# A change to a kernel

A Trainium2 kernel in Tile for eight cores. Each change is traced through the code before it is run; then its result is given, and at the end why.

## The inputs

From the reference program:

~~~python
D_MODEL = 2048
BATCH = 1
SEQ = 512
DEPTH = 1
HEAD_DIM = 128
GDN_HEADS = 8
GDN_WIDTH = GDN_HEADS * HEAD_DIM
GDN_CONV = 4
GDN_CHUNK = 64
MOBA_HEADS = 8
MOBA_WIDTH = MOBA_HEADS * HEAD_DIM
MOBA_BLOCK = 256
MOBA_TOPK = 3
MOBA_QCHUNK = 32
ROPE_THETA = 10000.0
EPS = 1e-6
N_BRANCH = 2
SPLIT_SIZES = [3 * GDN_WIDTH, GDN_WIDTH, GDN_HEADS, GDN_HEADS,
               3 * MOBA_WIDTH, MOBA_WIDTH, N_BRANCH * D_MODEL]
SPLIT_POINTS = [int(s) for s in np.cumsum(SPLIT_SIZES)[:-1]]
IN_COLS = int(sum(SPLIT_SIZES))
kernel_name = "hybrid_gdn_moba_gated_merge"
_drawn_inputs = setup_float32
def setup_float32(seed: int = 0) -> dict:
    key = jax.random.key(0)
    ks = jax.random.split(key, 14)
    f32 = jnp.float32
    x = jax.random.normal(ks[0], (BATCH, SEQ, D_MODEL), f32)
    norm_w = 1.0 + 0.02 * jax.random.normal(ks[1], (DEPTH, D_MODEL), f32)
    w_in = jax.random.normal(ks[2], (DEPTH, D_MODEL, IN_COLS), f32) * D_MODEL ** -0.5
    gdn_conv_w = jax.random.normal(ks[3], (DEPTH, GDN_CONV, 3 * GDN_WIDTH), f32) * GDN_CONV ** -0.5
    gdn_a_log = jnp.log(jax.random.uniform(ks[4], (DEPTH, GDN_HEADS), f32, 1.0, 16.0))
    dt = jnp.exp(jax.random.uniform(ks[5], (DEPTH, GDN_HEADS), f32, np.log(1e-3), np.log(1e-1)))
    gdn_dt_bias = dt + jnp.log(-jnp.expm1(-dt))
    gdn_norm_w = 1.0 + 0.02 * jax.random.normal(ks[6], (DEPTH, HEAD_DIM), f32)
    moba_q_norm_w = 1.0 + 0.02 * jax.random.normal(ks[7], (DEPTH, HEAD_DIM), f32)
    moba_k_norm_w = 1.0 + 0.02 * jax.random.normal(ks[8], (DEPTH, HEAD_DIM), f32)
    w_out_gdn = jax.random.normal(ks[9], (DEPTH, GDN_WIDTH, D_MODEL), f32) * GDN_WIDTH ** -0.5
    w_out_moba = jax.random.normal(ks[10], (DEPTH, MOBA_WIDTH, D_MODEL), f32) * MOBA_WIDTH ** -0.5
    w_o = jax.random.normal(ks[11], (DEPTH, D_MODEL, D_MODEL), f32) * D_MODEL ** -0.5
    return {"x": x, "norm_w": norm_w, "w_in": w_in, "gdn_conv_w": gdn_conv_w,
            "gdn_a_log": gdn_a_log, "gdn_dt_bias": gdn_dt_bias, "gdn_norm_w": gdn_norm_w,
            "moba_q_norm_w": moba_q_norm_w, "moba_k_norm_w": moba_k_norm_w,
            "w_out_gdn": w_out_gdn, "w_out_moba": w_out_moba, "w_o": w_o}
def setup_float32(seed=0):
    import zlib
    import numpy as np
    out = dict(_drawn_inputs(seed))
    spreads = {}
    factors = {'norm_w': 5.157, 'gdn_norm_w': 8.0, 'moba_q_norm_w': 8.0, 'moba_k_norm_w': 8.0}
    for name, (base, spread) in spreads.items():
        noise = np.random.default_rng([zlib.crc32(name.encode()), seed]).standard_normal(out[name].shape)
        drawn = base * np.exp(spread * noise) if base else spread * noise
        out[name] = __import__('jax').numpy.asarray(drawn.astype(out[name].dtype))
    for name, factor in factors.items():
        out[name] = (out[name] * factor).astype(out[name].dtype)
    return out
def setup_inputs():
    return {k: jnp.asarray(v).astype(jnp.bfloat16) for k, v in setup_float32(0).items()}
~~~

## The kernel

This version passes the check below. Parts that the changes do not touch are left out, as marked.

~~~python
import numpy as np
import ml_dtypes
from collections import deque
import concourse.bass as bass
from concourse import mybir
from concourse.libnrt import PhysicalAddress, get_dma_mask_from_physical, logical_to_physical_core_id
BF = mybir.dt.bfloat16
F32 = mybir.dt.float32
F32R = mybir.dt.float32r
ACT = mybir.ActivationFunctionType
OP = mybir.AluOpType
EPS = 1e-6
T = 512
C_GQ, C_GK, C_GV, C_GZ, C_GB = 0, 1024, 2048, 3072, 4096
C_MQ, C_MK, C_MV, C_MZ, C_GG, C_GM = 4112, 5136, 6160, 7184, 8208, 10256
LEVELS = (1, 2, 4, 8, 16, 32, 64)
def input_shard_spec():
    return {"x": (None, ("core_a", "core_b", "hbm"), None)}
def _tables():
    bf = ml_dtypes.bfloat16
    i = np.arange(128)
    upper = i[:, None] <= i[None, :]
# ... lines 23 to 48 left out
def kernel(tc, ins, outs):
# ... lines 50 to 54 left out
    V, S, G, PE = nc.vector, nc.scalar, nc.gpsimd, nc.tensor
    with tc.tile_pool(name="sb", bufs=1) as sb, \
         tc.tile_pool(name="tmp", bufs=1) as tmp, \
         tc.tile_pool(name="tmp2", bufs=2) as tmp2, \
         tc.tile_pool(name="wp", bufs=8) as wp, \
         tc.tile_pool(name="ctp", bufs=3) as ctp, \
         tc.tile_pool(name="pj", bufs=2, space=bass.MemoryType.PSUM) as pj, \
         tc.tile_pool(name="pg", bufs=3, space=bass.MemoryType.PSUM) as pg, \
         tc.tile_pool(name="pm", bufs=3, space=bass.MemoryType.PSUM) as pm:
        def st(name, shape, dt=BF):
            return sb.tile(shape, dt, name=name)
        recs = []
        def rec(tag, t):
            if recs:
                recs[0](tag, t)
            return t
        def small_ps(shape, dt=F32, pool=None):
            pool = pool or pm
            tag = "pm" if pool is pm else "pg"
            t = pool.tile([128, 512 if dt == F32 else 1024], dt, name="sm", tag=tag)
            rec(tag, t)
            v = t[:, 0:int(np.prod(shape))]
            return v if len(shape) == 1 else v.rearrange("p (a b) -> p a b", a=shape[0])
        ea = st("ea", [128, 8, T])
# ... lines 79 to 85 left out
        ET = mybir.EngineType
# ... lines 87 to 93 left out
        KS = [(8 * h + 2 * j + c, j, 2 * c + h) for j in range(4) for c in range(2) for h in range(2)]
        def hk(j, kk, a=None):
            v = hTs[j][:].rearrange("p r (k t) -> p r k t", k=4)[:, :, kk, :]
            return v if a is None else v[:, 2 * a:2 * a + 2, :]
        def wt_(name):
            return wp.tile([128, 2048], BF, name=name, tag="w")
        def load_w(t, ks, col, n):
            nc.sync.dma_start(out=t,
                              in_=w[ks[0] * 128:ks[1] * 128, bass.ds(pid * n + col, n)].rearrange("(k p) c -> p k c", p=128))
        def wtile(name, col):
            t = wt_(name)[:].rearrange("p (k c) -> p k c", c=128)
            load_w(t, (0, 16), col, 128)
            return t
# ... lines 107 to 130 left out
        wps = pj.tile([128, T], F32, name="wps", tag="pj")
# ... lines 132 to 146 left out
        tps = [pg.tile([128, 4, 128], BF, name="tp", tag="pg") for i in range(2)]
# ... lines 148 to 181 left out
        abp = pg.tile([128, T], F32, name="abp", tag="pg")
        psgk = pj.tile([128, T], F32, name="psgk", tag="pj")
        ps_g1 = [pm.tile([128, T], F32, name=f"psg1{ct}", tag="pm") for ct in range(2)]
        th1 = st("th1", [128, 2, 2, 256])
        def g1mm(ct, n):
            k, j, kk = KS[n]
            PE.matmul(ps_g1[ct][:], wg1[k // 8][:, k % 8, ct * 128:(ct + 1) * 128], hk(j, kk), start=(n == G1[0]), stop=(n == G1[15]))
# ... lines 189 to 200 left out
        def table(name, shape, dt=BF):
            t = st(name, shape, dt)
            nc.sync.dma_start(out=t[:].bitcast(F32) if dt == F32R else t[:], in_=tab[name][tuple(slice(None) for _ in shape)])
            return t
# ... lines 205 to 208 left out
        vecs2 = st("vecs2", [3, 128])
# ... lines 210 to 230 left out
        def colslab(name, src):
            t = wt_(name)[:].rearrange("p (k c) -> p k c", c=256)
            nc.sync.dma_start(out=t, in_=src[:, bass.ds(pid * 256, 256)].rearrange("(k p) c -> p k c", p=128))
            return t
# ... lines 235 to 247 left out
        clk = [0.0]
        ev = {}
        R = {}
        streams = []
        fillers = deque()
        avail, lastuse, rings = {}, {}, {}
        busy = {"V": [], "S": [], "G": []}
        def key(a):
            return (a if isinstance(a, bass.AP) else a[:]).tensor.name
        def place(eng, t, cost):
            prev = 0.0
            for i, (b, e) in enumerate(busy[eng]):
                t0 = max(prev, t)
                if b - t0 >= cost:
                    busy[eng].insert(i, (t0, t0 + cost))
                    return t0 + cost
                prev = max(prev, e)
            t0 = max(prev, t)
            busy[eng].append((t0, t0 + cost))
            return t0 + cost
        class Model:
            def __init__(self, eng, name):
                self.eng, self.name = eng, name
            def __getattr__(self, op):
                fn = getattr(self.eng, op)
                def call(*args, **kw):
                    aps = [a for a in list(args) + list(kw.values()) if isinstance(a, bass.AP)]
                    n = max(int(np.prod(a.shape[1:])) for a in aps)
                    o = args[0]
                    wide = any(a.space == bass.MemoryType.PSUM or a.dtype != BF for a in aps if int(np.prod(a.shape[1:])) > 16)
                    if self.name == "V":
                        c = 0.07 + n * (0.00104 if wide or op == "scalar_tensor_tensor" else 0.00052)
                    elif self.name == "S":
                        c = 0.1 + n * 0.00084 + (1.3 if ACT.Softplus in args else 0.0)
                    else:
                        c = 0.16 + 0.2 * n if kw.get("op") == OP.pow else 0.05 + n * 0.0022
                    t = clk[0]
                    for a in aps:
                        if a is not o:
                            t = max(t, avail.get(key(a), 0.0))
                    end = place(self.name, t + 0.1, c)
                    for a in aps:
                        lastuse[key(a)] = max(lastuse.get(key(a), 0.0), end)
                    avail[key(o)] = max(avail.get(key(o), 0.0), end + 0.1)
                    return fn(*args, **kw)
                return call
        V, S, G = Model(nc.vector, "V"), Model(nc.scalar, "S"), Model(nc.gpsimd, "G")
        def slot_free(pool):
            ring = rings.get(pool, [])
            n = 2 if pool == "pj" else 3
            return lastuse.get(ring[-n], 0.0) if len(ring) >= n else 0.0
        def note(pool, t):
            rings.setdefault(pool, []).append(key(t))
            return t
        recs.append(note)
        def pe(out_, ops, cost):
            for a in ops:
                clk[0] = max(clk[0], avail.get(key(a), 0.0))
            clk[0] += cost
            avail[key(out_)] = clk[0] + 0.1
            lastuse[key(out_)] = max(lastuse.get(key(out_), 0.0), clk[0])
        def mm(out_, lhsT, rhs, start, stop, n, passes=1):
            PE.matmul(out_, lhsT, rhs, start=start, stop=stop)
            pe(out_, (lhsT, rhs), max(n, 48) * passes * 0.263 / 512)
        def tr(out_, in_):
            PE.transpose(out_, in_, eye[:])
            pe(out_, (in_,), 0.066)
        def need(*tiles, slot=None):
            return ("need", [key(t) for t in tiles], slot)
        def fire(name, lat=0.0):
            ev[name] = clk[0] + lat
        def ready(r):
            if isinstance(r, tuple) and r[0] == "need":
                return max([avail.get(k, 0.0) + 0.1 for k in r[1]] + [slot_free(r[2]) + 0.1 if r[2] else 0.0])
            if isinstance(r, tuple):
                return max(ev.get(n, 1e9) for n in r)
            return r
        def spawn(gen, high=False):
            streams.append([0.0, gen, high])
        def step(s):
# ... lines 328 to 334 left out
            except StopIteration:
                streams.remove(s)
        def run():
            while streams or fillers:
                s = next((s for s in streams if ready(s[0]) <= clk[0]), None)
                if s is not None:
                    step(s)
                elif fillers:
                    fillers.popleft()()
                else:
                    clk[0] = min(ready(s[0]) for s in streams)
        def fill_project(name, wt):
            def one(n):
                if n == 0:
                    R[name] = rec("pj", pj.tile([128, T], F32, name=name + "_ps", tag="pj"))
                k, j, kk = KS[n]
                mm(R[name][:], wt[:, k, :], hk(j, kk), n == 0, n == 15, T)
                if n == 15:
                    fire(name)
            fillers.extend((lambda n=n: one(n)) for n in range(16))
        def fill_ab(n):
            k, j, kk = KS[n]
            g4 = n % 4
            mm(abp[32 * g4:32 * g4 + 32, :], wab[:, k, :], hk(j, kk), n < 4, n >= 12, T // 4)
            if n == 15:
                fire("ab")
        def fill_g1(ct, n):
            g1mm(ct, n)
            clk[0] += 0.263
            if n == G1[15]:
                S.activation(th1[:, :, ct, :], ps_g1[ct][:].rearrange("p (h t) -> p h t", h=2), ACT.Tanh, scale=0.5)
        th2 = [st(f"th2{h}", [128, 2, 256]) for h in range(2)]
        def fill_g2(h, ct, n):
            if ct == 0 and n == 0:
                R["g2"] = rec("pj", pj.tile([128, 2, 256], F32, name="g2ps", tag="pj"))
            k, j, kk = KS[n]
            mm(R["g2"][:, ct, :], wg2[k // 8][:, k % 8, ct * 128:(ct + 1) * 128], hk(j, kk)[:, 4 * h:4 * h + 4, :], n == 0, n == 15, 256)
            if ct == 1 and n == 15:
                S.activation(th2[h][:], R["g2"][:], ACT.Tanh, scale=0.5)
# ... lines 374 to 376 left out
        fillers.extend((lambda ct=ct, n=n: fill_g1(ct, n)) for n in G1[4:8] for ct in range(2))
        fillers.extend((lambda ct=ct, n=n: fill_g1(ct, n)) for ct in range(2) for n in G1[8:])
        for name, wt in (("mk", wmk), ("gv", wgv), ("mq", wmq), ("gq", wgq), ("mv", wmv), ("szg", wgz), ("szm", wmz)):
            fill_project(name, wt)
        fillers.extend((lambda h=h, ct=ct, n=n: fill_g2(h, ct, n)) for h in range(2) for ct in range(2) for n in range(16))
        def rsqrt_col(arg, name, dt=F32):
            r = st(name, [128, 4], dt)
            G.tensor_tensor(r[:], arg[:], mhalf[:], op=OP.pow)
            return r
        def colsum(sq, weight):
            ps = small_ps([4])
            for a in range(4):
                mm(ps[:, a:a + 1], sq[:, a * 128:(a + 1) * 128], weight[:], True, True, 32)
            return ps
        def rowcast(col, pool, tag):
            ps = rec(tag, pool.tile([128, T], F32, name="rc_ps", tag=tag))
            for a in range(4):
                mm(ps[:, a * 128:(a + 1) * 128], col[:, a:a + 1].to_broadcast([128, 128]), eyer[:], True, True, 128)
            return ps
        def conv_silu(ps, s, name):
            pre = tmp2.tile([128, T + 4], BF, name="pre")
            G.memset(pre[:, 0:4], 0.0)
            S.copy(pre[:, 4:], ps[:])
            acc = tmp2.tile([128, T], F32, name="cacc")
# ... lines 401 to 403 left out
            th = tmp.tile([128, T], F32, name="cth")
# ... lines 405 to 408 left out
        def square(sv):
            sq = tmp2.tile([128, T], BF, name="sq")
            S.activation(sq[:], sv, ACT.Square)
            return sq
        bcol, g, ncum, ecum, ekd = (st(n, [128, 4], F32) for n in ("bcol", "g", "ncum", "ecum", "ekd"))
        ecrow = st("ecrow", [128, T], F32)
        DT = st("DT", [128, 4, 128], F32)
        beta, rkinv, brk, nbrk, brk2, qeps = (st(n, [128, 4], F32) for n in ("beta", "rkinv", "brk", "nbrk", "brk2", "qeps"))
        nvT = st("nvT", [128, 3], F32)
        def s_nv():
            yield ("DT",)
            yield 2.0
            nv_ps = small_ps([4], BF)
            PE.transpose(nv_ps[:, 0:3], vecs2[:], eye[0:3, 0:3])
            V.tensor_copy(nvT[:], nv_ps[:, 0:3])
            V.tensor_scalar(nvT[:, 0:1], nvT[:, 0:1], 0.5, None, op0=OP.mult)
        def s_ab():
            adtf = st("adtf", [128, 2], F32)
            S.copy(adtf[:], adt[:])
            ea_ = st("expa", [128, 1], F32)
            S.activation(ea_[:], adt[:, 0:1], ACT.Exp)
            yield ("ab",)
            absb = st("absb", [128, T], F32R)
            S.copy(absb[:], abp[:])
            yield need(absb, slot="pm")
            abc = small_ps([4, 2])
            for a in range(4):
                mm(abc[:, a, :], absb[:, a * 128:(a + 1) * 128], selr[:], True, True, 32)
            S.activation(bcol[:], abc[:, :, 0], ACT.Tanh, scale=0.5)
            sp = st("sp", [128, 4], F32)
            S.activation(sp[:], abc[:, :, 1], ACT.Softplus, bias=adtf[:, 1:2])
            V.tensor_scalar(g[:], sp[:], ea_[:, 0:1], -1.0, op0=OP.mult, op1=OP.mult)
            gh = st("gh", [128, 2, 4])
            V.tensor_copy(gh[:, 0], g[:])
            V.tensor_tensor(gh[:, 1], g[:], gh[:, 0], op=OP.subtract)
            V.tensor_scalar(beta[:], bcol[:], 0.5, 0.5, op0=OP.mult, op1=OP.add)
            yield need(gh, slot="pm")
            cc_ps = small_ps([8])
            for i in range(2):
                mm(cc_ps[:, 0:4], cumu[:], gh[:, i], i == 0, i == 1, 32)
            for i in range(2):
                mm(cc_ps[:, 4:8], onesb[:], gh[:, i], i == 0, i == 1, 32)
            cr_ps = rec("pg", pg.tile([128, 4, 128], F32, name="cr_ps", tag="pg"))
            for p in range(4):
                for i in range(2):
                    mm(cr_ps[:, p, :], gh[:, i, p:p + 1].to_broadcast([128, 128]), cumu[:], i == 0, i == 1, 128)
            V.tensor_scalar(ncum[:], cc_ps[:, 0:4], -1.0, None, op0=OP.mult)
            V.tensor_tensor(ekd[:], cc_ps[:, 4:8], ncum[:], op=OP.add)
            cm = st("cm", [128, 4, 128], F32)
            V.tensor_tensor(cm[:], cr_ps[:], dmask[:].unsqueeze(1).to_broadcast([128, 4, 128]), op=OP.add)
            for p in range(4):
                S.activation(DT[:, p, :], cm[:, p, :], ACT.Exp, bias=ncum[:, p:p + 1])
            S.activation(ecum[:], cc_ps[:, 0:4], ACT.Exp)
            S.activation(ekd[:], ekd[:], ACT.Exp)
            S.activation(ecrow[:], cr_ps[:].rearrange("p a t -> p (a t)"), ACT.Exp)
            fire("DT", 0.5)
        def s_gk():
            yield ("gk",)
            R["kT"] = conv_silu(R["gk"], 1, "gk")
            sq = square(R["kT"][:])
            yield need(sq, slot="pm")
            ks_ps = colsum(sq, ones)
            kss = st("kss", [128, 4], F32)
            V.tensor_scalar(kss[:], ks_ps, EPS, None, op0=OP.add)
            rk = R["rk"] = rsqrt_col(kss, "rk")
            V.tensor_tensor(rkinv[:], kss[:], rk[:], op=OP.mult)
            yield ("DT",)
            yield need(rk, slot="pg")
            V.tensor_tensor(brk[:], beta[:], rk[:], op=OP.mult)
            V.tensor_tensor(brk2[:], brk[:], rk[:], op=OP.mult)
            kT = R["kT"]
            kk_ps = rec("pg", pg.tile([128, 4, 128], F32, name="kk_ps", tag="pg"))
            for p in range(4):
                sl = slice(p * 128, (p + 1) * 128)
                mm(kk_ps[:, p, :], kT[:, sl], kT[:, sl], True, True, 128)
            AT = st("AT", [128, 4, 128])
            for p in range(4):
                V.scalar_tensor_tensor(AT[:, p, :], kk_ps[:, p, :], brk2[:, p:p + 1], DT[:, p, :], op0=OP.mult, op1=OP.mult)
            CT = []
            def level(n):
                c = ctp.tile([128, 4, 128], BF, name="CT")
                (V if n < 3 else G).tensor_tensor(c[:], AT[:], lmask[:, n, :].unsqueeze(1).to_broadcast([128, 4, 128]), op=OP.mult)
                CT.append(c)
            level(0)
            XT = tmp2.tile([128, 4, 128], BF, name="XT")
            V.tensor_tensor(XT[:], CT[0][:], eye4, op=OP.add)
            level(1)
            level(2)
            yield need(XT, slot="pg")
            spawn(s_inv(CT, XT, level), True)
            V.tensor_scalar(nbrk[:], brk[:], -1.0, None, op0=OP.mult)
            V.tensor_tensor(ekd[:], ekd[:], rk[:], op=OP.mult)
            yield 5.0
            yield need(slot="pm")
            kt_ps = small_ps([4, 128], BF)
            for p in range(4):
                tr(kt_ps[:, p, :], kT[:, p * 128:(p + 1) * 128])
            V.tensor_tensor(rhs[:, :, 128:256], kt_ps, ecum[:].unsqueeze(2).to_broadcast([128, 4, 128]), op=OP.mult)
            V.tensor_tensor(kd[:], kt_ps, ekd[:].unsqueeze(2).to_broadcast([128, 4, 128]), op=OP.mult)
            fire("kt")
# ... lines 509 to 511 left out
        eyec4 = blk[:, 4, :].unsqueeze(1).to_broadcast([128, 4, 32])
        def spread(dst, src):
            V.tensor_tensor(dst[:].rearrange("p a (b c) -> p a b c", b=4), src.unsqueeze(2).to_broadcast([128, 4, 4, 32]),
                            blk[:, 0:4, :].unsqueeze(1).to_broadcast([128, 4, 4, 32]), op=OP.mult)
        def s_inv(CT, XT, level):
            X_ps = rec("pg", pg.tile([128, 4, 32], F32, name="X_ps", tag="pg"))
            for q in range(4):
                mm(X_ps[:, q, :], XT[:, q, :], blk[:, 4, :], True, True, 48)
            XX = tmp2.tile([128, 2, 4, 32], BF, name="XX")
            for b in range(4):
                p = slice(32 * b, 32 * b + 32)
                (S.copy if b < 2 else V.tensor_copy)(XX[p, 1], XT[p, :, p])
            S.copy(XX[:, 0], X_ps[:])
            for n in range(1, len(LEVELS)):
                yield need(*((XX,) if n < 5 else (X,)), CT[n], slot="pg")
                last = n == len(LEVELS) - 1
                packed = n < 5
                w = 32 if packed else 128
                W_ps = rec("pg", pg.tile([128, 4, w], F32, name="W_ps", tag="pg"))
                for q in range(4):
                    mm(W_ps[:, q, :], CT[n][:, q, :], XX[:, 0, q, :] if packed else X[:, q, :], True, True, max(w, 48))
                Vt = tmp2.tile([128, 4, 128], BF, name="Vt")
                if packed:
                    Vc = tmp2.tile([128, 4, 32], BF, name="Vc")
                    V.tensor_tensor(Vc[:], W_ps[:], eyec4, op=OP.add)
                    spread(Vt, Vc[:])
                else:
                    V.tensor_tensor(Vt[:], W_ps[:], eye4, op=OP.add)
                yield need(Vt, XT, slot="pg")
                if packed:
                    XN = rec("pg", pg.tile([128, 2, 4, 32], F32, name="XN_ps", tag="pg"))
                    for q in range(4):
                        mm(XN[:, 0, q, :], XT[:, q, :], Vc[:, q, :], True, True, 48)
                    for q in range(4):
                        mm(XN[:, 1, q, :], Vt[:, q, :], XX[:, 1, q, :], True, True, 48)
                    XX = tmp2.tile([128, 2, 4, 32], BF, name="XX")
                    S.copy(XX[:], XN[:])
                    XT = tmp2.tile([128, 4, 128], BF, name="XT")
                    if n == 4:
                        X = tmp2.tile([128, 4, 128], BF, name="X")
                        spread(X, XX[:, 0])
                    if n + 2 < len(LEVELS):
                        level(n + 2)
                    spread(XT, XX[:, 1])
                    continue
                if not last:
                    XB = rec("pg", pg.tile([128, 4, 128], F32, name="XB_ps", tag="pg"))
                    for q in range(4):
                        mm(XB[:, q, :], XT[:, q, :], Vt[:, q, :], True, True, 128)
                    X = tmp2.tile([128, 4, 128], BF, name="X")
                    S.copy(X[:], XB[:])
                if not last:
                    yield need(slot="pg")
                XA = rec("pg", pg.tile([128, 4, 128], F32, name="XA_ps", tag="pg"))
                for q in range(4):
                    mm(XA[:, q, :], Vt[:, q, :], XT[:, q, :], True, True, 128)
                XT = tmp2.tile([128, 4, 128], BF, name="XT")
                S.copy(XT[:], XA[:])
            R["XT"] = XT
            fire("inv")
        def s_gv():
            yield ("gv",)
            vT = conv_silu(R["gv"], 2, "gv")
            yield need(vT, slot="pm")
            vt_ps = small_ps([4, 128], BF)
            for p in range(4):
                tr(vt_ps[:, p, :], vT[:, p * 128:(p + 1) * 128])
            V.tensor_tensor(rhs[:, :, 0:128], vt_ps, rkinv[:].unsqueeze(2).to_broadcast([128, 4, 128]), op=OP.mult)
            fire("vt")
        qdec = st("qdec", [128, T])
        QDT = st("QDT", [128, 4, 128])
        def s_gq():
            yield ("gq",)
            qT = conv_silu(R["gq"], 0, "gq")
            sq = square(qT[:])
            G.tensor_tensor(qdec[:], qT[:], ecrow[:], op=OP.mult)
            yield need(sq, slot="pm")
            qs_ps = colsum(sq, ones)
            V.tensor_scalar(qeps[:], qs_ps, EPS, 128.0 * EPS, op0=OP.add, op1=OP.mult)
            yield ("DT",)
            yield need(R["rk"], slot="pm")
            qk_ps = rec("pm", pm.tile([128, 4, 128], F32, name="qk_ps", tag="pm"))
            for p in range(4):
                sl = slice(p * 128, (p + 1) * 128)
                mm(qk_ps[:, p, :], R["kT"][:, sl], qT[:, sl], True, True, 128)
            for p in range(4):
                V.scalar_tensor_tensor(QDT[:, p, :], qk_ps[:, p, :], R["rk"][:, p:p + 1], DT[:, p, :], op0=OP.mult, op1=OP.mult)
            fire("qdt")
# ... lines 600 to 602 left out
        def s_u(hp):
            yield ("inv", "kt", "vt")
            yield need(R["XT"], rhs, slot="pg")
            uw_ps = rec("pg", pg.tile([128, 2, 256], F32, name="uw_ps", tag="pg"))
            for q in range(2):
                mm(uw_ps[:, q, :], R["XT"][:, 2 * hp + q, :], rhs[:, 2 * hp + q, :], True, True, 256)
            bsl = slice(2 * hp, 2 * hp + 2)
            V.tensor_tensor(u[:, bsl, :], uw_ps[:, :, 0:128], brk[:, bsl].unsqueeze(2).to_broadcast([128, 2, 128]), op=OP.mult)
            V.tensor_tensor(wn[:, bsl, :], uw_ps[:, :, 128:256], nbrk[:, bsl].unsqueeze(2).to_broadcast([128, 2, 128]), op=OP.mult)
            fire(f"u{hp}")
        def s_state():
            yield ("u0",)
            yield need(u, kd, slot="pg")
            Ss = [None]
            MT = st("MT", [128, 4, 128])
            def state(c):
                S_ps = small_ps([128], pool=pg)
                mm(S_ps, kd[:, c, :], u[:, c, :], True, c == 0, 128)
                if c:
                    mm(S_ps, MT[:, c, :], Ss[c][:], False, True, 128)
                Sn = st(f"S{c + 1}", [128, 128])
                if c:
                    V.scalar_tensor_tensor(Sn[:], Ss[c][:], ecrow[:, c * 128 + 127:c * 128 + 128], S_ps, op0=OP.mult, op1=OP.add)
                else:
                    V.tensor_copy(Sn[:], S_ps)
                Ss.append(Sn)
            state(0)
            yield ("u1",)
            yield need(wn, slot="pg")
            M_ps = small_ps([2, 128], pool=pg)
            for p in range(1, 3):
                mm(M_ps[:, p - 1, :], wn[:, p, :], kd[:, p, :], True, True, 128)
            S.copy(MT[:, 1:3, :], M_ps)
            yield need(MT, Ss[1], slot="pg")
            state(1)
            yield ("qdt",)
            yield need(QDT, slot="pg")
            Z_ps = rec("pg", pg.tile([128, 4, 128], F32, name="Z_ps", tag="pg"))
            for p in range(4):
                mm(Z_ps[:, p, :], wn[:, p, :], QDT[:, p, :], True, True, 128)
            ZT = st("ZT", [128, T])
            V.tensor_tensor(ZT[:], Z_ps[:].rearrange("p a t -> p (a t)"), qdec[:], op=OP.add)
            yield need(Ss[2], slot="pg")
            state(2)
            yield need(ZT, slot="pg")
            o_ps = rec("pg", pg.tile([128, T], F32, name="o_ps", tag="pg"))
            for c in range(4):
                csl = slice(c * 128, c * 128 + 128)
                if c == 3:
                    yield need(Ss[3])
                mm(o_ps[:, csl], u[:, c, :], QDT[:, c, :], True, c == 0, 128)
                if c:
                    mm(o_ps[:, csl], Ss[c][:], ZT[:, csl], False, True, 128)
            osq = square(o_ps[:])
            yield need(osq, slot="pm")
            om_ps = colsum(osq, onesm)
            fo = st("fo", [128, 4], F32)
            V.tensor_tensor(fo[:], om_ps, qeps[:], op=OP.add)
            fo = rsqrt_col(fo, "fo2", F32R)
            yield ("szgr",)
            yield need(fo, slot="pg")
            fo_ps = rowcast(fo, pg, "pg")
            og = tmp.tile([128, T], F32, name="og")
            V.scalar_tensor_tensor(og[:], o_ps[:], nvT[:, 0:1], R["szg"][:], op0=OP.mult, op1=OP.mult)
            V.tensor_tensor(oa[:], og[:], fo_ps[:], op=OP.mult)
            gather(0, ea[:], oa[:], "R p f -> S p R f")
        def s_z(name):
            yield (name,)
            ps = R[name]
            th = tmp.tile([128, T], F32, name="zth")
            S.activation(th[:], ps[:], ACT.Tanh, scale=0.5)
            sz = st(name, [128, T])
            V.scalar_tensor_tensor(sz[:], th[:], 1.0, ps[:], op0=OP.add, op1=OP.mult)
            R[name] = sz
            fire(name + "r")
        scale = 128.0 ** -0.5
        def s_rope(name, nv, norm_rows):
            yield (name,)
            ps = R[name]
            xw = tmp2.tile([128, T], F32, name="xw")
            S.activation(xw[:], ps[:], ACT.Copy, scale=nvT[:, nv:nv + 1])
            sq = tmp2.tile([128, T], BF, name="sqm")
            S.activation(sq[:], ps[:], ACT.Square)
            t1 = tmp2.tile([128, T], F32, name="t1")
            G.tensor_tensor(t1[:], xw[:], cos[:], op=OP.mult)
            yield need(sq, slot="pm")
            ms = colsum(sq, onesm)
            f = st(name + "f", [128, 4], F32)
            V.tensor_scalar(f[:], ms, EPS, None, op0=OP.add)
            f = rsqrt_col(f, name + "f2", F32R if norm_rows else F32)
            t2 = tmp2.tile([128, T], F32, name="t2")
            for h in range(2):
                hs, ds = slice(64 - 64 * h, 128 - 64 * h), slice(64 * h, 64 * h + 64)
                V.tensor_tensor(t2[ds, :], xw[hs, :], sin[hs, :], op=OP.mult)
            o = st(name + "r", [128, T], F32R)
            if norm_rows:
                V.tensor_tensor(t1[:], t1[:], t2[:], op=OP.add)
                yield need(f, slot="pm")
                f_ps = rowcast(f, pm, "pm")
                V.tensor_tensor(o[:], t1[:], f_ps[:], op=OP.mult)
            else:
                V.tensor_tensor(o[:], t1[:], t2[:], op=OP.add)
                V.tensor_scalar(f[:], f[:], scale, None, op0=OP.mult)
                R["fq"] = f
            R[name + "r"] = o
            fire(name + "r")
        mv = st("mv", [128, 4, 128])
        def s_mv():
            yield ("mv",)
            mvT = st("mvT", [128, T])
            S.copy(mvT[:], R["mv"][:])
            yield need(mvT, slot="pm")
            mv_ps = small_ps([4, 128], BF)
            for a in range(4):
                tr(mv_ps[:, a, :], mvT[:, a * 128:(a + 1) * 128])
            S.copy(mv[:], mv_ps)
            fire("mvr")
        ob = [st(f"ob{h}", [128, 256]) for h in range(2)]
        def s_att(i):
            yield ("mkr", "mqr") + ((f"att{i - 2}",) if i > 1 else ())
            yield need(R["mqr"], R["mkr"], slot="pm")
            mq, mk, fq = R["mqr"], R["mkr"], R["fq"]
            n = 128 * (i + 1)
            s_ps = rec("pm", pm.tile([128, T], F32, name="s_ps", tag="pm"))
            mm(s_ps[:, 0:n], mq[:, i * 128:(i + 1) * 128], mk[:, 0:n], True, True, n)
            V.tensor_tensor(s_ps[:, i * 128:n], s_ps[:, i * 128:n], cmask[:], op=OP.add)
            mx = tmp2.tile([128, 1], F32, name="mx")
            V.reduce_max(mx[:], s_ps[:, 0:n], axis=mybir.AxisListType.X)
            nmx = tmp2.tile([128, 1], F32, name="nmx")
            V.scalar_tensor_tensor(nmx[:], mx[:], -1.0, fq[:, i:i + 1], op0=OP.mult, op1=OP.mult)
            pe_ = tmp2.tile([128, T], F32, name="pexp")
            rsum = tmp2.tile([128, 1], F32, name="rsum")
            S.activation(pe_[:, 0:n], s_ps[:, 0:n], ACT.Exp, bias=nmx[:, 0:1], scale=fq[:, i:i + 1], accum_out=rsum[:, 0:1])
            rinv = tmp2.tile([128, 1], F32, name="rinv")
            V.reciprocal(rinv[:], rsum[:])
            pn = tmp2.tile([128, T], BF, name="pn")
            V.tensor_scalar(pn[:, 0:n], pe_[:, 0:n], rinv[:, 0:1], None, op0=OP.mult)
            yield need(pn, slot="pm")
            pt_ps = small_ps([T], BF)
            for j in range(i + 1):
                tr(pt_ps[:, j * 128:(j + 1) * 128], pn[:, j * 128:(j + 1) * 128])
            fire(f"att{i}")
            PT = st(f"PT{i}", [128, T])
            S.copy(PT[:, 0:n], pt_ps[:, 0:n])
            yield ("mvr", "szmr")
            yield need(PT, mv, slot="pm")
            ot_ps = small_ps([128])
            for j in range(i + 1):
                mm(ot_ps, mv[:, j, :], PT[:, j * 128:(j + 1) * 128], j == 0, j == i, 128)
            V.scalar_tensor_tensor(ob[i // 2][:, (i % 2) * 128:(i % 2) * 128 + 128], ot_ps, 0.5, R["szm"][:, i * 128:(i + 1) * 128],
                                   op0=OP.mult, op1=OP.mult)
            R[f"ob{i}"] = True
            if f"ob{i ^ 1}" in R:
                h = i // 2
                gather(1 + h, eb[h][:], ob[h][:], "R p f -> S p R f")
        mg = [[st(f"mg{h}{j}", [128, 256]) for j in range(2)] for h in range(2)]
        def ystage(h, ct):
            hs = slice(h * 256, h * 256 + 256)
            ps = rec("pj", pj.tile([128, 2, 256], F32, name="yps", tag="pj"))
            for n, (e, wt) in enumerate(((ea[:, :, hs], wog), (eb[h][:], wom))):
                for r in range(8):
                    PE.matmul(ps[:, n, :], wt[:, r, ct * 128:(ct + 1) * 128], e[:, r, :], start=(r == 0), stop=(r == 7))
            t = [tmp2.tile([128, 256], F32, name=f"yt{n}") for n in range(2)]
            V.scalar_tensor_tensor(t[0][:], th1[:, h, ct, :], 1.0, ps[:, 0, :], op0=OP.add, op1=OP.mult)
            V.scalar_tensor_tensor(t[1][:], th2[h][:, ct, :], 1.0, ps[:, 1, :], op0=OP.add, op1=OP.mult)
            V.tensor_tensor(mg[h][ct][:], t[0][:], t[1][:], op=OP.add)
        with tc.collective(replica_groups=groups, sems=4,
                           shared_outs=[ea[:], xr[:]] + [t[:] for t in eb]) as cc:
            def gather(sem, dst, src, pat):
                inc = cc.remote_dma_broadcast_einops(dst, src, remote_sem=cc.sems[sem], repeat=pat)
                cc.wait_inc(cc.sems[sem], inc, acquire=[dst])
            for gen in (s_ab(), s_nv(), s_gk(), s_u(0), s_u(1), s_state()):
                spawn(gen, True)
            for gen in (s_gv(), s_gq(), s_rope("mk", 2, True), s_rope("mq", 1, False), s_mv(),
                        s_z("szm"), s_att(0), s_att(1), s_att(2), s_att(3), s_z("szg")):
                spawn(gen)
            run()
            inc = cc.remote_dma_broadcast_einops(xr[:], x64[:], remote_sem=cc.sems[3], rearrange="R p S f -> S p R f")
            cc.wait_inc(cc.sems[3], inc, acquire=[xr[:]])
            xr2 = xr[:].rearrange("p (a b) f -> p b a f", b=2)
# ... lines 783 to 786 left out
        with tc.collective(replica_groups=groups, sems=12,
# ... lines 788 to 791 left out
                    gather(2 * h + ct, em[h][ct][:], mg[h][ct][:], "R p f -> S p R f")
            osbs = []
            for a, b0, nb in parts:
                ps = rec("pj", pj.tile([128, 128 * nb], F32, name="ops", tag="pj"))
                tsl = slice((a % 2) * 128, (a % 2) * 128 + 128)
                csl = slice(b0 * 128, (b0 + nb) * 128)
                for n in range(16):
# ... lines 799 to 804 left out
            for arm in tc.SwitchCoreId([ET.Pool], n=128):
# ... lines 806 to 810 left out
                for i, (a, b0, nb) in enumerate(parts):
# ... lines 812 to 815 left out
                    if rank == 0:
                        cc.wait_inc(cc.sems[4 + i], nb * sum(bin(m).count("1") for m in masks),
                                    acquire=[fin[a][:, b0 * 1024:(b0 + nb) * 1024]])
            with tc.If(pid < 1):
# ... lines 820 to 824 left out
~~~

## The check

Each version is built for the chip and then run in the instruction-level simulator with its race detector on. The run must end, and the outputs must be finite and agree with the reference within bounds. A version can fail by a data race, a semaphore race, a deadlock, NaN or inf, wrong values, a read of memory that it has not written, or a refusal by the build. The simulator fills memory that was never written with NaN and refuses most reads of bytes that still belong to an earlier tile. Tile gives a tile its slot at its first write; tiles of one tag take their slots in the order in which the code first writes them, while other ready work may be reordered; a deadlock over slots is found when the kernel is built.

## Change 1, to the kernel above

~~~diff
--- before.py
+++ after.py
@@ -63,16 +63,10 @@
          tc.tile_pool(name="pm", bufs=3, space=bass.MemoryType.PSUM) as pm:
         def st(name, shape, dt=BF):
             return sb.tile(shape, dt, name=name)
-        recs = []
-        def rec(tag, t):
-            if recs:
-                recs[0](tag, t)
-            return t
         def small_ps(shape, dt=F32, pool=None):
             pool = pool or pm
             tag = "pm" if pool is pm else "pg"
             t = pool.tile([128, 512 if dt == F32 else 1024], dt, name="sm", tag=tag)
-            rec(tag, t)
             v = t[:, 0:int(np.prod(shape))]
             return v if len(shape) == 1 else v.rearrange("p (a b) -> p a b", a=shape[0])
         ea = st("ea", [128, 8, T])
@@ -252,64 +246,94 @@
         fillers = deque()
         avail, lastuse, rings = {}, {}, {}
         busy = {"V": [], "S": [], "G": []}
+        pending = []
+        live = [True]
         def key(a):
             return (a if isinstance(a, bass.AP) else a[:]).tensor.name
+        def flush(t):
+            while pending and pending[0][0] <= t:
+                pending.pop(0)[3]()
+        def flush_touch(k):
+            last = max((p[:2] for p in pending if k in p[2]), default=None)
+            while last is not None and pending and pending[0][:2] <= last:
+                pending.pop(0)[3]()
         def place(eng, t, cost):
             prev = 0.0
             for i, (b, e) in enumerate(busy[eng]):
                 t0 = max(prev, t)
                 if b - t0 >= cost:
                     busy[eng].insert(i, (t0, t0 + cost))
-                    return t0 + cost
+                    return t0
                 prev = max(prev, e)
             t0 = max(prev, t)
             busy[eng].append((t0, t0 + cost))
-            return t0 + cost
+            return t0
         class Model:
             def __init__(self, eng, name):
                 self.eng, self.name = eng, name
             def __getattr__(self, op):
                 fn = getattr(self.eng, op)
                 def call(*args, **kw):
+                    if not live[0]:
+                        return fn(*args, **kw)
                     aps = [a for a in list(args) + list(kw.values()) if isinstance(a, bass.AP)]
+                    outs_ = [args[0]] + ([kw["accum_out"]] if "accum_out" in kw else [])
                     n = max(int(np.prod(a.shape[1:])) for a in aps)
-                    o = args[0]
                     wide = any(a.space == bass.MemoryType.PSUM or a.dtype != BF for a in aps if int(np.prod(a.shape[1:])) > 16)
                     if self.name == "V":
                         c = 0.07 + n * (0.00104 if wide or op == "scalar_tensor_tensor" else 0.00052)
                     elif self.name == "S":
-                        c = 0.1 + n * 0.00084 + (1.3 if ACT.Softplus in args else 0.0)
+                        c = 0.1 + n * 0.00084 + (2.6 if ACT.Softplus in args else 0.0)
                     else:
                         c = 0.16 + 0.2 * n if kw.get("op") == OP.pow else 0.05 + n * 0.0022
                     t = clk[0]
                     for a in aps:
-                        if a is not o:
-                            t = max(t, avail.get(key(a), 0.0))
-                    end = place(self.name, t + 0.1, c)
+                        t = max(t, lastuse.get(key(a), 0.0) if any(a is o for o in outs_) else avail.get(key(a), 0.0))
+                    t0 = place(self.name, t + 0.08, c)
                     for a in aps:
-                        lastuse[key(a)] = max(lastuse.get(key(a), 0.0), end)
-                    avail[key(o)] = max(avail.get(key(o), 0.0), end + 0.1)
-                    return fn(*args, **kw)
+                        if any(a is o for o in outs_):
+                            avail[key(a)] = max(avail.get(key(a), 0.0), t0 + c + 0.1)
+                        else:
+                            lastuse[key(a)] = max(lastuse.get(key(a), 0.0), t0 + c)
+                    pending.append((t0, seq[0], {key(a) for a in aps}, lambda: fn(*args, **kw)))
+                    seq[0] += 1
+                    pending.sort(key=lambda p: p[:2])
                 return call
+        seq = [0]
         V, S, G = Model(nc.vector, "V"), Model(nc.scalar, "S"), Model(nc.gpsimd, "G")
+        class Ring:
+            def __init__(self, pool, bufs):
+                self.pool, self.bufs = pool, bufs
+            def tile(self, shape, dt, name, tag=None):
+                ring = rings.setdefault(tag or (id(self.pool), name), [])
+                if len(ring) >= self.bufs:
+                    flush_touch(ring[-self.bufs])
+                t = self.pool.tile(shape, dt, name=name, **({"tag": tag} if tag else {}))
+                ring.append(key(t))
+                return t
+        tmp, tmp2, ctp, pj, pg, pm = (Ring(p, n) for p, n in ((tmp, 1), (tmp2, 2), (ctp, 3), (pj, 2), (pg, 3), (pm, 3)))
         def slot_free(pool):
             ring = rings.get(pool, [])
             n = 2 if pool == "pj" else 3
             return lastuse.get(ring[-n], 0.0) if len(ring) >= n else 0.0
-        def note(pool, t):
-            rings.setdefault(pool, []).append(key(t))
-            return t
-        recs.append(note)
         def pe(out_, ops, cost):
             for a in ops:
-                clk[0] = max(clk[0], avail.get(key(a), 0.0))
+                lastuse[key(a)] = max(lastuse.get(key(a), 0.0), clk[0] + cost)
             clk[0] += cost
             avail[key(out_)] = clk[0] + 0.1
             lastuse[key(out_)] = max(lastuse.get(key(out_), 0.0), clk[0])
+        def sync(*ops):
+            for a in ops:
+                clk[0] = max(clk[0], avail.get(key(a), 0.0))
+            flush(clk[0])
+            for a in ops:
+                flush_touch(key(a))
         def mm(out_, lhsT, rhs, start, stop, n, passes=1):
+            sync(lhsT, rhs)
             PE.matmul(out_, lhsT, rhs, start=start, stop=stop)
             pe(out_, (lhsT, rhs), max(n, 48) * passes * 0.263 / 512)
         def tr(out_, in_):
+            sync(in_)
             PE.transpose(out_, in_, eye[:])
             pe(out_, (in_,), 0.066)
         def need(*tiles, slot=None):
@@ -346,7 +370,7 @@
         def fill_project(name, wt):
             def one(n):
                 if n == 0:
-                    R[name] = rec("pj", pj.tile([128, T], F32, name=name + "_ps", tag="pj"))
+                    R[name] = pj.tile([128, T], F32, name=name + "_ps", tag="pj")
                 k, j, kk = KS[n]
                 mm(R[name][:], wt[:, k, :], hk(j, kk), n == 0, n == 15, T)
                 if n == 15:
@@ -359,14 +383,15 @@
             if n == 15:
                 fire("ab")
         def fill_g1(ct, n):
+            flush(clk[0])
             g1mm(ct, n)
-            clk[0] += 0.263
+            pe(ps_g1[ct], (), 0.263)
             if n == G1[15]:
                 S.activation(th1[:, :, ct, :], ps_g1[ct][:].rearrange("p (h t) -> p h t", h=2), ACT.Tanh, scale=0.5)
         th2 = [st(f"th2{h}", [128, 2, 256]) for h in range(2)]
         def fill_g2(h, ct, n):
             if ct == 0 and n == 0:
-                R["g2"] = rec("pj", pj.tile([128, 2, 256], F32, name="g2ps", tag="pj"))
+                R["g2"] = pj.tile([128, 2, 256], F32, name="g2ps", tag="pj")
             k, j, kk = KS[n]
             mm(R["g2"][:, ct, :], wg2[k // 8][:, k % 8, ct * 128:(ct + 1) * 128], hk(j, kk)[:, 4 * h:4 * h + 4, :], n == 0, n == 15, 256)
             if ct == 1 and n == 15:
@@ -389,7 +414,7 @@
                 mm(ps[:, a:a + 1], sq[:, a * 128:(a + 1) * 128], weight[:], True, True, 32)
             return ps
         def rowcast(col, pool, tag):
-            ps = rec(tag, pool.tile([128, T], F32, name="rc_ps", tag=tag))
+            ps = pool.tile([128, T], F32, name="rc_ps", tag=tag)
             for a in range(4):
                 mm(ps[:, a * 128:(a + 1) * 128], col[:, a:a + 1].to_broadcast([128, 128]), eyer[:], True, True, 128)
             return ps
@@ -416,12 +441,14 @@
         beta, rkinv, brk, nbrk, brk2, qeps = (st(n, [128, 4], F32) for n in ("beta", "rkinv", "brk", "nbrk", "brk2", "qeps"))
         nvT = st("nvT", [128, 3], F32)
         def s_nv():
-            yield ("DT",)
-            yield 2.0
+            yield ("ab",)
+            yield 4.0
             nv_ps = small_ps([4], BF)
             PE.transpose(nv_ps[:, 0:3], vecs2[:], eye[0:3, 0:3])
+            pe(nv_ps, (vecs2,), 0.1)
             V.tensor_copy(nvT[:], nv_ps[:, 0:3])
             V.tensor_scalar(nvT[:, 0:1], nvT[:, 0:1], 0.5, None, op0=OP.mult)
+            fire("nv")
         def s_ab():
             adtf = st("adtf", [128, 2], F32)
             S.copy(adtf[:], adt[:])
@@ -448,7 +475,7 @@
                 mm(cc_ps[:, 0:4], cumu[:], gh[:, i], i == 0, i == 1, 32)
             for i in range(2):
                 mm(cc_ps[:, 4:8], onesb[:], gh[:, i], i == 0, i == 1, 32)
-            cr_ps = rec("pg", pg.tile([128, 4, 128], F32, name="cr_ps", tag="pg"))
+            cr_ps = pg.tile([128, 4, 128], F32, name="cr_ps", tag="pg")
             for p in range(4):
                 for i in range(2):
                     mm(cr_ps[:, p, :], gh[:, i, p:p + 1].to_broadcast([128, 128]), cumu[:], i == 0, i == 1, 128)
@@ -477,7 +504,7 @@
             V.tensor_tensor(brk[:], beta[:], rk[:], op=OP.mult)
             V.tensor_tensor(brk2[:], brk[:], rk[:], op=OP.mult)
             kT = R["kT"]
-            kk_ps = rec("pg", pg.tile([128, 4, 128], F32, name="kk_ps", tag="pg"))
+            kk_ps = pg.tile([128, 4, 128], F32, name="kk_ps", tag="pg")
             for p in range(4):
                 sl = slice(p * 128, (p + 1) * 128)
                 mm(kk_ps[:, p, :], kT[:, sl], kT[:, sl], True, True, 128)
@@ -514,7 +541,7 @@
             V.tensor_tensor(dst[:].rearrange("p a (b c) -> p a b c", b=4), src.unsqueeze(2).to_broadcast([128, 4, 4, 32]),
                             blk[:, 0:4, :].unsqueeze(1).to_broadcast([128, 4, 4, 32]), op=OP.mult)
         def s_inv(CT, XT, level):
-            X_ps = rec("pg", pg.tile([128, 4, 32], F32, name="X_ps", tag="pg"))
+            X_ps = pg.tile([128, 4, 32], F32, name="X_ps", tag="pg")
             for q in range(4):
                 mm(X_ps[:, q, :], XT[:, q, :], blk[:, 4, :], True, True, 48)
             XX = tmp2.tile([128, 2, 4, 32], BF, name="XX")
@@ -527,7 +554,7 @@
                 last = n == len(LEVELS) - 1
                 packed = n < 5
                 w = 32 if packed else 128
-                W_ps = rec("pg", pg.tile([128, 4, w], F32, name="W_ps", tag="pg"))
+                W_ps = pg.tile([128, 4, w], F32, name="W_ps", tag="pg")
                 for q in range(4):
                     mm(W_ps[:, q, :], CT[n][:, q, :], XX[:, 0, q, :] if packed else X[:, q, :], True, True, max(w, 48))
                 Vt = tmp2.tile([128, 4, 128], BF, name="Vt")
@@ -539,7 +566,7 @@
                     V.tensor_tensor(Vt[:], W_ps[:], eye4, op=OP.add)
                 yield need(Vt, XT, slot="pg")
                 if packed:
-                    XN = rec("pg", pg.tile([128, 2, 4, 32], F32, name="XN_ps", tag="pg"))
+                    XN = pg.tile([128, 2, 4, 32], F32, name="XN_ps", tag="pg")
                     for q in range(4):
                         mm(XN[:, 0, q, :], XT[:, q, :], Vc[:, q, :], True, True, 48)
                     for q in range(4):
@@ -555,14 +582,14 @@
                     spread(XT, XX[:, 1])
                     continue
                 if not last:
-                    XB = rec("pg", pg.tile([128, 4, 128], F32, name="XB_ps", tag="pg"))
+                    XB = pg.tile([128, 4, 128], F32, name="XB_ps", tag="pg")
                     for q in range(4):
                         mm(XB[:, q, :], XT[:, q, :], Vt[:, q, :], True, True, 128)
                     X = tmp2.tile([128, 4, 128], BF, name="X")
                     S.copy(X[:], XB[:])
                 if not last:
                     yield need(slot="pg")
-                XA = rec("pg", pg.tile([128, 4, 128], F32, name="XA_ps", tag="pg"))
+                XA = pg.tile([128, 4, 128], F32, name="XA_ps", tag="pg")
                 for q in range(4):
                     mm(XA[:, q, :], Vt[:, q, :], XT[:, q, :], True, True, 128)
                 XT = tmp2.tile([128, 4, 128], BF, name="XT")
@@ -590,7 +617,7 @@
             V.tensor_scalar(qeps[:], qs_ps, EPS, 128.0 * EPS, op0=OP.add, op1=OP.mult)
             yield ("DT",)
             yield need(R["rk"], slot="pm")
-            qk_ps = rec("pm", pm.tile([128, 4, 128], F32, name="qk_ps", tag="pm"))
+            qk_ps = pm.tile([128, 4, 128], F32, name="qk_ps", tag="pm")
             for p in range(4):
                 sl = slice(p * 128, (p + 1) * 128)
                 mm(qk_ps[:, p, :], R["kT"][:, sl], qT[:, sl], True, True, 128)
@@ -603,7 +630,7 @@
         def s_u(hp):
             yield ("inv", "kt", "vt")
             yield need(R["XT"], rhs, slot="pg")
-            uw_ps = rec("pg", pg.tile([128, 2, 256], F32, name="uw_ps", tag="pg"))
+            uw_ps = pg.tile([128, 2, 256], F32, name="uw_ps", tag="pg")
             for q in range(2):
                 mm(uw_ps[:, q, :], R["XT"][:, 2 * hp + q, :], rhs[:, 2 * hp + q, :], True, True, 256)
             bsl = slice(2 * hp, 2 * hp + 2)
@@ -637,7 +664,7 @@
             state(1)
             yield ("qdt",)
             yield need(QDT, slot="pg")
-            Z_ps = rec("pg", pg.tile([128, 4, 128], F32, name="Z_ps", tag="pg"))
+            Z_ps = pg.tile([128, 4, 128], F32, name="Z_ps", tag="pg")
             for p in range(4):
                 mm(Z_ps[:, p, :], wn[:, p, :], QDT[:, p, :], True, True, 128)
             ZT = st("ZT", [128, T])
@@ -645,7 +672,7 @@
             yield need(Ss[2], slot="pg")
             state(2)
             yield need(ZT, slot="pg")
-            o_ps = rec("pg", pg.tile([128, T], F32, name="o_ps", tag="pg"))
+            o_ps = pg.tile([128, T], F32, name="o_ps", tag="pg")
             for c in range(4):
                 csl = slice(c * 128, c * 128 + 128)
                 if c == 3:
@@ -677,7 +704,7 @@
             fire(name + "r")
         scale = 128.0 ** -0.5
         def s_rope(name, nv, norm_rows):
-            yield (name,)
+            yield (name, "nv")
             ps = R[name]
             xw = tmp2.tile([128, T], F32, name="xw")
             S.activation(xw[:], ps[:], ACT.Copy, scale=nvT[:, nv:nv + 1])
@@ -723,7 +750,7 @@
             yield need(R["mqr"], R["mkr"], slot="pm")
             mq, mk, fq = R["mqr"], R["mkr"], R["fq"]
             n = 128 * (i + 1)
-            s_ps = rec("pm", pm.tile([128, T], F32, name="s_ps", tag="pm"))
+            s_ps = pm.tile([128, T], F32, name="s_ps", tag="pm")
             mm(s_ps[:, 0:n], mq[:, i * 128:(i + 1) * 128], mk[:, 0:n], True, True, n)
             V.tensor_tensor(s_ps[:, i * 128:n], s_ps[:, i * 128:n], cmask[:], op=OP.add)
             mx = tmp2.tile([128, 1], F32, name="mx")
@@ -758,7 +785,7 @@
         mg = [[st(f"mg{h}{j}", [128, 256]) for j in range(2)] for h in range(2)]
         def ystage(h, ct):
             hs = slice(h * 256, h * 256 + 256)
-            ps = rec("pj", pj.tile([128, 2, 256], F32, name="yps", tag="pj"))
+            ps = pj.tile([128, 2, 256], F32, name="yps", tag="pj")
             for n, (e, wt) in enumerate(((ea[:, :, hs], wog), (eb[h][:], wom))):
                 for r in range(8):
                     PE.matmul(ps[:, n, :], wt[:, r, ct * 128:(ct + 1) * 128], e[:, r, :], start=(r == 0), stop=(r == 7))
@@ -769,6 +796,7 @@
         with tc.collective(replica_groups=groups, sems=4,
                            shared_outs=[ea[:], xr[:]] + [t[:] for t in eb]) as cc:
             def gather(sem, dst, src, pat):
+                flush_touch(key(src))
                 inc = cc.remote_dma_broadcast_einops(dst, src, remote_sem=cc.sems[sem], repeat=pat)
                 cc.wait_inc(cc.sems[sem], inc, acquire=[dst])
             for gen in (s_ab(), s_nv(), s_gk(), s_u(0), s_u(1), s_state()):
@@ -776,7 +804,10 @@
             for gen in (s_gv(), s_gq(), s_rope("mk", 2, True), s_rope("mq", 1, False), s_mv(),
                         s_z("szm"), s_att(0), s_att(1), s_att(2), s_att(3), s_z("szg")):
                 spawn(gen)
-            run()
+            with tc.manual_schedule(engines={ET.DVE, ET.Activation, ET.Pool}):
+                run()
+                flush(1e9)
+            live[0] = False
             inc = cc.remote_dma_broadcast_einops(xr[:], x64[:], remote_sem=cc.sems[3], rearrange="R p S f -> S p R f")
             cc.wait_inc(cc.sems[3], inc, acquire=[xr[:]])
             xr2 = xr[:].rearrange("p (a b) f -> p b a f", b=2)
@@ -792,7 +823,7 @@
                     gather(2 * h + ct, em[h][ct][:], mg[h][ct][:], "R p f -> S p R f")
             osbs = []
             for a, b0, nb in parts:
-                ps = rec("pj", pj.tile([128, 128 * nb], F32, name="ops", tag="pj"))
+                ps = pj.tile([128, 128 * nb], F32, name="ops", tag="pj")
                 tsl = slice((a % 2) * 128, (a % 2) * 128 + 128)
                 csl = slice(b0 * 128, (b0 + nb) * 128)
                 for n in range(16):
~~~

### Trace

1. Hunks in order, effects only.
 - `recs`/`rec` go; `small_ps` no longer records.
 - The model hunk adds `pending`, `live`, `flush`, `flush_touch`. `place` returns a start, not an end. `call` queues the instruction as a lambda keyed by `(t0, seq)`.
 - `Ring` wraps `tmp, tmp2, ctp, pj, pg, pm` (1, 2, 3, 2, 3, 3 slots). `pe` now only records; `sync` advances the clock and flushes.
 - `fill_g1` gains `flush` and `pe`; `th1` reads of `ps_g1` become deferred.
 - All `rec(tag, pool.tile(...))` become plain `pool.tile(...)`: tags pj, pg, pm.
 - `s_nv` waits for `ab` plus 4.0, and fires `nv`; `s_rope` waits for `nv`.
 - `gather` flushes its source; `run()` goes inside `tc.manual_schedule` with `flush(1e9)`, then `live[0] = False`.
 No shape, bank layout or semaphore number changes.

2. Does the deferral capture the right call? `lambda: fn(*args, **kw)` closes over the locals of one `call`, so each entry keeps its own arguments. `seq = [0]` is assigned after the class but before any call. `(Ring(p, n) for p, n in ((tmp, 1), ...))` evaluates its outer tuple first, so the real pools are wrapped, and `pool is pm` in `small_ps` compares against the rebound name. `Ring.tile` passes `name=` on; `st` already returns `sb.tile(shape, dt, name=name)` with no variable and one buffer, so an explicit name separates tiles. Tags survive the wrapper.

3. Can a reader be emitted before its writer? The writer sets `avail = t0 + c + 0.1`. The reader takes `t = max(t, avail)`, then `place(t + 0.08)`, which never returns less than its argument. First trip: `S.copy(absb, abp)` has n = 512, c = 0.53; a reader starts at least 0.71 after it. The list is sorted by start, and every pop takes the front, so producers leave first. `flush_touch` also pops a prefix. An instruction queued later with a smaller start than one already popped is emitted afterwards, which is its source order anyway. Read-after-write holds for a reader queued after its writer.

4. Can a write overtake an older read? An output AP takes `lastuse`, and a reader sets `lastuse = t0 + c`, so the writer starts later. In place: `V.tensor_scalar(nvT[:, 0:1], nvT[:, 0:1], ...)` builds two AP objects; `a is o` matches only the first, so the second takes `avail`. The `accum_out` AP is in `outs_`, so `rsum` gets an `avail`, and `V.reciprocal(rinv[:], rsum[:])` follows it.

5. Write after write is not covered: an output consults `lastuse` only, never `avail`. Is any region written twice with no read between? `pre` is written at 0:4 and 4:; `AT`, `DT`, `QDT` per `p`; `XX` in halves and quadrants; `rhs` in 0:128 and 128:256; `t2` per partition half. `ekd`, `t1` and `f` are rewritten in place, hence through an input. All printed cases are disjoint or chained; `conv_silu` is partly left out, so its middle stays undecided.

6. Can PE read an operand whose writer is still queued? `mm` and `tr` call `sync`, which ends with `flush_touch(key(a))` on each operand before `PE.matmul`. A broadcast operand such as `col[:, a:a + 1].to_broadcast(...)` still names its tensor. Two PE calls bypass it: `g1mm`, reading `wg1` and `hk`, which no printed Model call writes, and `PE.transpose(nv_ps[:, 0:3], vecs2[:], ...)`. `vecs2` is no Model output in the printed lines; its fill lies in left-out lines before the Model exists. Nothing queued is missed.

7. Slots. For `XT` (2 slots): index 0 in `s_gk`, 1 at n = 1, 2 at n = 2. Creating index 2 flushes everything touching index 0, whose PE readers (X_ps, XN at n = 1) were emitted. `CT` (3): `level(3)` at n = 1 replaces CT[0], read only by the XT add; last, `level(6)` at n = 4 replaces CT[3], whose W matmul came at n = 3. `pexp` and `pn` for att 2 wait for `att0`, fired after att 0's transposes. `zth` and `cth` (1): the second creation flushes the first's users. First writes out of order between two live tiles do no harm, since the tile whose place is needed has no queued user.

8. PSUM tiles made before `Ring` are not counted: `ps_g1` holds two of three pm slots until its `ct` 0 matmuls end. Question: can pm jam? X0 = abc, with nv_ps and cc_ps following. The second tile needs abc's release: its readers are `bcol` and Softplus on ACT, depending on abc matmuls already emitted and on `adtf`, queued earlier. If no `ps_g1` slot is free by then, cc_ps needs nv_ps's release: the DVE copy of 3 columns, queued earlier at the earliest gap; `ncum` is larger (4 columns) and starts later, so cannot slip ahead. cc_ps's last reader `ecum` follows the DT exponentials, which need `cr_ps`, written on PE before any later pm tile of that chain. No queue order waits on a later tile.

9. pg starts with two `tps` and `abp`; the copy out of `abp` is forced by `sync(absb)` before abc. pj starts with `wps` and `psgk`; `mk` and `gv` take their slots, and the deferred `S.copy(pre[:, 4:], ps[:])` depends on `psgk` alone if that is `R["gk"]` (assignment left out). `mq`, third in the ring, flushes users of `mk`.

10. That rests on rope `mk` having run before `mq` needs the slot, and rope now also waits for `nv`. If `nv` fired late, `mq` matmuls would precede the nv transpose. Count: after G1[4:8] there remain 8 + 16 = 24 matmuls of 0.263, 6.3 µs, then `mk`'s 16, 4.2 µs, then `gv`'s 16 before `mq` starts. `nv` comes about 4 after `ab`, from a stream spawned among the first. Whether `step` makes 4.0 relative is left out, but an absolute 4.0 is earlier still. The new gate also orders `nvT` before the rope scale.

11. Reads ordered only by time: `qdec` uses `ecrow` before `yield ("DT",)`. `gq` is the fourth projection, about 17 µs past G1, while DT needs roughly Softplus 2.7 plus a few µs. `rkinv` in `s_gv` is made in `s_gk` before its DT wait, ahead of `gv`. Both writers exist first with wide margin.

12. Gathers: `flush_touch(key(src))` precedes the send, so `oa` and both halves of `ob[h]` are emitted; the second half is queued before `R[f"ob{i ^ 1}"]` is tested. `x64`, `ystage` and later code come after `flush(1e9)`, with `live[0]` false calling directly, so `th1` and `th2` are written. Fixed order on three engines follows emission order, which steps 3 to 7 show respects the dependencies traced there, for readers queued after their writers; the Trainium skill's big-picture page says engines run in parallel and need semaphores between them, and those are still derived from the emitted order.

13. Weighing: no certain fault was found. The riskiest access is a deferred PSUM reader against reuse of its slot, closed by `flush_touch(ring[-self.bufs])`, followed by PE operands, closed by `sync`. Residual risk lies in slot deadlock under the fixed order and in left-out lines. The forecast is a pass.

Verdict before the run: it passes the check (chance of passing: 80 in 100).

### Result

The version passed the check.

## Why change 1 passed

A near version read memory that it had not written, or went out of bounds:

~~~text
concourse.bass_interp.WorkerFailure: Worker process crashed during simulation: 1 (exit code 1), 2 (exit code 1), 3 (exit code 1), 4 (exit code 1), 5 (exit code 1), 6 (exit code 1), 7 (exit code 1), 8 (exit code 1)
Worker 1 raised RuntimeError: Attempt to read data for sbuf tensor nvT_345 (id: 85) accessed memory that's uninitialized
(The other workers' errors are in this exception's `raised`, and on stderr.)
~~~

From that version to this one:

~~~diff
--- before.py
+++ after.py
@@ -442,6 +442,6 @@
         nvT = st("nvT", [128, 3], F32)
         def s_nv():
-            yield ("DT",)
-            yield 2.0
+            yield ("ab",)
+            yield 4.0
             nv_ps = small_ps([4], BF)
             PE.transpose(nv_ps[:, 0:3], vecs2[:], eye[0:3, 0:3])
@@ -449,4 +449,5 @@
             V.tensor_copy(nvT[:], nv_ps[:, 0:3])
             V.tensor_scalar(nvT[:, 0:1], nvT[:, 0:1], 0.5, None, op0=OP.mult)
+            fire("nv")
         def s_ab():
             adtf = st("adtf", [128, 2], F32)
@@ -704,5 +705,5 @@
         scale = 128.0 ** -0.5
         def s_rope(name, nv, norm_rows):
-            yield (name,)
+            yield (name, "nv")
             ps = R[name]
             xw = tmp2.tile([128, T], F32, name="xw")
~~~

The place that broke in the near version is `nvT`: one short stream writes it and `s_rope` reads it in `scale=nvT[:, nv:nv + 1]`. `s_nv` now ends with `fire("nv")` and `s_rope` starts with `yield (name, "nv")`, so a rope is stepped only after the `nvT` writes are queued. `avail` then puts its read later, and `pending` emits by start time.

The near version lacks both lines; its `s_nv` waits for `("DT",)` and `yield 2.0`. The message, a read of uninitialized `nvT_345`, follows from a reader queued before the writer: `avail.get(key(a), 0.0)` gives 0.0, and nothing holds the read back. The message names no instruction; the reader is likely the `mk` rope.

The kernel before the change has the same two waits without an event. Only its modelled clock kept them apart, likely helped by charging Softplus 1.3, where this version charges 2.6.

`("ab",)` with `yield 4.0` also matters, likely: `mq` reuses the `pj` slot of `mk`. If the gate opened late, `mq` matmuls would be emitted before the `nv` transpose. Whether that order would jam is open (not run).

The rule, a read must be queued after its write, comes from the code and the message.

On a chip. No chip run of this version is shown, and a pass in the simulator leaves that open.

The trace in hindsight. Step 10 decided it: "The new gate also orders `nvT` before the rope scale". Step 13 ranks PSUM slot reuse as riskiest instead.

Step 10, "after G1[4:8] there remain 8 + 16 = 24 matmuls": the 8 are G1[4:8] itself; after it 16 remain, 4.2 µs. Step 6, "Two PE calls bypass it": `ystage` has a third `PE.matmul`, harmless after `flush(1e9)`.

Step 8 assumes `nv_ps` before `cc_ps`; the printed lines leave that order open. Its "`ecum` follows the DT exponentials" holds only in source order: `ecum` needs `cc_ps` alone, so `place` may put it in an earlier ACT gap, which is harmless. Step 1, "`pe` now only records": it still does `clk[0] += cost`; only the wait for operands moved to `sync`. Steps 5, 6, 9 and 10 rest partly on left-out lines. Steps 10 and 11 use timing estimates. The `og` read of `nvT` has no `nv` gate and was not examined. The pass settles the slot-deadlock doubt for the build.

To carry over. When a change queues instructions by modelled time, check that every reader of a tile written by another stream is queued after that write, safest by a wait for an event fired after the write is queued, and that the event cannot come so late that a reused slot blocks its producer.
